# A change to a kernel

A Trainium2 kernel in raw Bass. Each change is traced through the code before it is run; then its result is given, and at the end why.

## The inputs

From the reference program:

~~~python
D_MODEL = 2048
BATCH = 1
SEQ = 256
DEPTH = 1
CHUNK = 64
N_META = 16
Q_BLOCK = 128
N_BRANCH = 2
BRANCH_WIDTH = D_MODEL // 2
HD_A = 128
H_A = BRANCH_WIDTH // HD_A
KV_A = H_A // 2
ROT_A = HD_A // 4
H_IDX = D_MODEL // 128
D_IDX = 64
ROT_IDX = D_IDX // 4
TOPK_MAX = 256
DK_B = 128
H_B = BRANCH_WIDTH // DK_B
DV_B = BRANCH_WIDTH // H_B
ROPE_THETA = 500000.0
EPS = 1e-6
SPLIT_SIZES = (H_A * HD_A, KV_A * HD_A, KV_A * HD_A, BRANCH_WIDTH,
               H_IDX * D_IDX, D_IDX, H_IDX,
               H_B * DK_B, H_B * DK_B, H_B * DV_B, BRANCH_WIDTH,
               N_BRANCH * D_MODEL)
N_IN = sum(SPLIT_SIZES)
GRID_W = 64
HEAD_DIM = 128
N_Q_HEADS = 8
N_KV_HEADS = 2
Q_PER_KV = N_Q_HEADS // N_KV_HEADS
ATTN_W = N_Q_HEADS * HEAD_DIM
KV_W = N_KV_HEADS * HEAD_DIM
ROPE_THETA_2 = 10000.0
HYENA_W = D_MODEL - ATTN_W
HYENA_GROUPS = 8
HYENA_ORDER = 2
SHORT_TAPS = 3
FILTER_EMB = 33
FILTER_HIDDEN = 64
DECAY_TARGET = 1e-2
FAST_DECAY_PCT = 0.3
def setup_inputs(seed=0):
    out = dict(first_inputs(seed))
    for name, value in second_inputs(seed + 1).items():
        if name != "x":
            out[name + "_2"] = value
    return out
def setup_inputs(seed=0):
    import zlib
    import numpy as np
    out = dict(_drawn_inputs(seed))
    spreads = {}
    factors = {'hgrn_lb_logits': 8.0,
     'norm_g': 3.246,
     'q_norm_g': 8.0,
     'k_norm_g': 8.0,
     'idx_k_norm_g': 5.973,
     'hgrn_out_norm_g': 17.35,
     'b_gate_2': 64.0,
     'hy_conv_b_2': 52.792,
     'flt_b1_2': 64.0,
     'flt_b2_2': 64.0,
     'flt_b3_2': 64.0,
     'flt_freq_2': 64.0,
     'q_norm_g_2': 37.091,
     'k_norm_g_2': 28.661,
     'mix_norm_g_2': 2.901,
     'flt_w1_2': 8.0,
     'flt_w2_2': 8.0,
     'flt_w3_2': 8.0,
     'flt_w4_2': 8.0,
     'ffn_norm_g_2': 8.0}
    for name, (base, spread) in spreads.items():
        noise = np.random.default_rng([zlib.crc32(name.encode()), seed]).standard_normal(out[name].shape)
        drawn = base * np.exp(spread * noise) if base else spread * noise
        out[name] = __import__('jax').numpy.asarray(drawn.astype(out[name].dtype))
    for name, factor in factors.items():
        out[name] = (out[name] * factor).astype(out[name].dtype)
    return out
~~~

## The kernel

This version passes the check below. Parts that the changes do not touch are left out, as marked.

~~~python
import math
from contextlib import ExitStack
import numpy as np
import concourse.bass as bass
from concourse import mybir
F32 = mybir.dt.float32
F32R = mybir.dt.float32r
I32 = mybir.dt.int32
ALU = mybir.AluOpType
ACT = mybir.ActivationFunctionType
AX_X = mybir.AxisListType.X
P = 128
D = 2048
T = 256
NT = T // P
META = 16
TM = META + T
KEYS = ((0, 72), (72, 72), (144, 128))
KT = D // P
W = 512
EPS = 1e-6
BW = D // 2
BKT = BW // P
HA, KVA, HD = 8, 4, 128
HI, DI = 16, 64
TOPK = 64
CHUNK = 64
# ... lines 28 to 33 stand in the diff
C_WI, C_QB, C_FB, C_IB, C_ZB, C_GATES = 4160, 4176, 5200, 6224, 7248, 8272
HQ2, HKV2 = 8, 2
U_W = 3 * BW
PROJ2_W = U_W + BW + 2 * HKV2 * HD
FEATS, HID = 33, 64
D_FF = 5632
FKT = D_FF // P
GRID_W = 64
NEG, TAKEN, BIG = -2.0e38, -3.0e38, 1.0e30
ROUND = 12582912.0
PI_1 = 3.140625
PI_2 = float((np.array([math.pi - PI_1], np.float32).view(np.uint32) & np.uint32(0xFFFFF000)).view(np.float32)[0])
PI_3 = float(np.float32(math.pi - PI_1 - PI_2))
def hybrid_layers(nc, a, out):
    ctx = ExitStack()
    with ctx:
        base = 4224
        spot = [base]
        def at(name, shape, dt, offset):
            return nc.alloc_sbuf_tensor_at(name, shape, dt, offset=offset)
        def place(name, shape, dt=F32):
            t = at(name, shape, dt, spot[0])
            spot[0] += -(-4 * int(np.prod(shape[1:])) // 32) * 32
            return t
        raw = place("raw", [P, 4, 4, W])
# ... lines 59 to 66 stand in the diff
        vec_a = place("vec_a", [P, 96])
        vec_b = place("vec_b", [P, 74])
        vec_c = place("vec_c", [P, 37])
        g_q = place("g_q", [P, HD])
        g_k = place("g_k", [P, HD])
        g_i = place("g_i", [P, DI])
        g_o = place("g_o", [P, HD])
        g_q2 = place("g_q2", [P, HD])
        g_k2 = place("g_k2", [P, HD])
        rope_a = place("rope_a", [P, NT, 2, ROT_A // 2])
        rope_am = place("rope_am", [META, 2, ROT_A // 2])
        rope_i = place("rope_i", [P, NT + 1, 2, ROT_I // 2])
        rope_2 = place("rope_2", [P, NT, 2, 2, 32])
        masks_at = spot[0]
        masks = place("masks", [P, LEVELS + 1, P], I32)
        ones = place("ones", [P, 1])
        ms = place("ms", [P, 16])
        rt = place("rt", [P, 16])
        rs = place("rs", [P, 16])
        nw = place("nw", [P, 16])
        rx = place("rx", [P, 4])
        sm = place("sm", [P, 3, 4])
        lb = place("lb", [P, 3, HB])
        feat_sum = place("feat_sum", [P, P])
        w1_hi = place("w1_hi", [P, FEATS + 1], F32R)
        w1_lo = place("w1_lo", [P, FEATS])
        inv_norm = place("inv_norm", [P, BKT])
        top8 = place("top8", [P, 8])
# ... lines 95 to 101 stand in the diff
        rsq = place("rsq", [P, 2, NT, 4])
        gcol = place("gcol", [P, 1])
# ... lines 104 to 118 stand in the diff
        y_at = spot_at(y0, FAR)
        y_hi = at("y_hi", [P, 2, BKT, T], F32R, y_at)
        y_lo = at("y_lo", [P, 2, BKT, T], F32R, y_at + 16 * KB)
        kw_raw = at("kw_raw", [P, KT, DI + HI], F32, y0)
        kw_hi = at("kw_hi", [P, KT, DI + HI], F32R, y0 + 5 * KB)
        kw_lo = at("kw_lo", [P, KT, DI + HI], F32R, y0 + 10 * KB)
        mg = at("mg", [P, KT, META], F32, y0 + 20 * KB)
        kwt = at("kwt", [DI + HI, TM], F32, y0 + 15 * KB)
        sqj = at("sqj", [P, P], F32, y0 + 31 * KB + 512)
        xt = at("xt", [P, NT, D], F32, d0)
        xm = at("xm", [META, D], F32, d0 + 16 * KB)
        junk = at("junk", [P, D], F32, d0 + 32 * KB)
        stage_a = at("stage_a", [96, P], F32, d0 + 40 * KB)
        stage_b = at("stage_b", [74, P], F32, d0 + 41 * KB)
        stage_c = at("stage_c", [37, P], F32, d0 + 42 * KB)
        z = at("z", [P, NT, D], F32, d0)
        sq = at("sq", [P, W], F32, x1_at + 13 * KB)
        v = at("v", [P, len(KEYS), KVA * HD], F32, d0 + 16 * KB)
        fbt = at("fbt", [P, HB, TM], F32, d0 + 21 * KB + 512)
        ib = at("ib", [P, NT, BW], F32, d0 + 30 * KB)
        ibm = at("ibm", [META, BW], F32, d0 + 38 * KB)
        FM_SLOTS = 3
        ibt = at("ibt", [P, FM_SLOTS, TM], F32, d0 + 42 * KB)
# ... lines 142 to 154 stand in the diff
        qt = at("qt", [P, HA, T], F32, a0)
        kt = at("kt", [P, KVA, TM], F32, a0 + 8 * KB)
        qit = at("qit", [P, HI // 2, T], F32, a0 + 14 * KB)
        kit = at("kit", [P, TM], F32, a0 + 22 * KB)
        wi = at("wi", [P, NT, HI], F32, a0 + 24 * KB + 512)
        s0 = a0 + 24 * KB + 640
        score = at("score", [P, NT, TM], F32, s0)
        relu = at("relu", [P, 2, 2 * TM], F32, s0 + 2176)
        logit = at("logit", [P, 2, TM], F32, s0 + 2176)
        silu_a = at("silu_a", [P, BW], F32, a0 + 18 * KB)
        prob = at("prob", [P, 2, TM], F32, s0 + 2 * 2176)
        pt = at("pt", [P, 2, 3, P], F32, a0 + 14 * KB)
        g0 = a0
        forget = at("forget", [P, 4, TM], F32, g0)
        back = at("back", [P, 4, TM], F32, g0 + 4352)
        hkey = at("hkey", [P, 4, TM], F32, g0 + 2 * 4352)
        hq = at("hq", [P, 4, T], F32, g0 + 3 * 4352)
        ql = at("ql", [P, 4, T], F32, g0 + 3 * 4352 + 4096)
# ... lines 173 to 179 left out
        sg = at("sg", [P, 2, NT, W], F32, d0 + 38 * KB)
        sg_early = at("sg_early", [P, 2, 2, NT, W], F32, x1_at)
        mt = at("mt", [P, NT, W], F32, d0 + 46 * KB)
        junk2 = at("junk2", [P, D], F32, h_at)
        x1t = at("x1t", [P, 4, 2, 4, T], F32R, d0)
        filt = at("filt", [P, 2, 4, W], F32, d0 + 60 * KB)
        f_arg = at("f_arg", [P, P], F32, d0)
        f_n = at("f_n", [P, P], F32, d0 + 512)
        f_m = at("f_m", [P, P], F32, d0 + 1024)
        f_r = at("f_r", [P, P], F32, d0 + 1536)
        f_h = at("f_h", [P, P], F32, d0 + 2048)
        f_w2 = at("f_w2", [P, P], F32, d0 + 2560)
        f_w3 = at("f_w3", [P, P], F32, d0 + 3072)
        f_w4 = at("f_w4", [P, 2 * BW], F32, d0 + 4 * KB)
        decay = at("decay", [P, NT, BW], F32, d0 + 12 * KB)
        taps = at("taps", [P, 2, NT, BW], F32, d0 + 20 * KB)
        absd = at("absd", [P, 2, NT, BW], F32, d0 + 36 * KB)
        t_cos = at("t_cos", [P, 2, P], F32, d0 + 76 * KB)
# ... lines 198 to 204 stand in the diff
        uq = at("uq", [P, 2, NT, W], F32, h_at + 8 * KB)
        zt = at("zt", [P, NT, BW], F32, h_at + 8 * KB)
        sq2 = at("sq2", [P, W], F32, h_at + 16 * KB)
        u = at("u", [P, 2, 2, T], F32, d0 + 32 * KB)
        dgm = at("dgm", [P, T], F32, d0 + 46 * KB)
        onesm = at("onesm", [P, P], F32, d0 + 47 * KB)
        ukv = at("ukv", [P, NT, W], F32, d0 + 40 * KB)
        kt2 = at("kt2", [P, HKV2, T], F32, d0 + 44 * KB)
        p2 = at("p2", [P, 2, 2, T], F32, d0 + 46 * KB)
        pt2 = at("pt2", [P, 2, 2, NT, P], F32, d0 + 50 * KB)
        spec = at("spec", [P, 4, W], F32, d0 + 48 * KB)
# ... lines 216 to 222 stand in the diff
        mt2 = at("mt2", [P, 4, T], F32, h_at + 16 * KB)
        hid = at("hid", [P, FKT, T], F32, d0)
        hid_junk = at("hid_junk", [P, D], F32, d0)
        st_at = spot_at(d0 + 76 * KB, FAR)
        st_hi = at("st_hi", [P, 2, 4, T], F32R, d0 + 44 * KB + FAR - PHASE)
        st_lo = at("st_lo", [P, 2, 4, T], F32R, st_at)
        gact = at("gact", [P, 4, T], F32, d0 + 60 * KB)
        hact = at("hact", [P, 4, T], F32, d0 + 64 * KB)
        dg2 = at("dg2", [P, T], F32, d0 + 68 * KB)
        onesq2 = at("onesq2", [P, P], F32, d0 + 70 * KB)
        zf = at("zf", [P, 3, 3, P], F32, x1_at)
        prod = at("prod", [P, 3, P], F32, x1_at + 4608)
        rest = at("rest", [P, 3, P], F32, x1_at + 6144)
        part = at("part", [P, 3, P], F32, x1_at + 7680)
        names = ["total", "shift", "lost", "lost2"]
        gp = {n: at(n, [P, P], F32, x1_at + 9216 + 512 * i) for i, n in enumerate(names)}
        ps = [ctx.enter_context(nc.psum_tensor(f"ps{i}", [P, W], F32)) for i in range(8)]
        def sem(name):
# ... lines 241 to 397 left out
        CHUNK_OF = {c[0]: n for n, c in enumerate(CHUNKS)}
# ... lines 399 to 402 left out
        CHUNKS2 = [U_W, U_W + W, U_W + BW] + [W * i for i in U_ORDER]
# ... lines 404 to 412 left out
        FM = [n for n, c in enumerate(CHUNKS) if c[2]]
# ... lines 414 to 434 left out
        H_BANK = [2 + k % 6 for k in range(KT)]
        IDX_AT = QI_AT[1] + 7
        IDX_UNITS = [(0, list(range(e + 6 * u, min(e + 6 * u + 6, HI), 2))) for u in range(3) for e in range(2)] \
            + [(1, [h]) for h in range(HI)]
# ... lines 439 to 459 left out
        assert HG_AT[0] >= ZB_AT + 4 and TOP_AT[1] + 8 < ATT_AT + 2 * HA and HG_END[1] + 10 <= 8 * Q_P1
# ... lines 461 to 494 left out
        def turned_operand(e):
            def part(w):
                hi, lo = [x1t[:, w // 2, i, 2 * (w % 2):2 * (w % 2) + 2, :] if e in (1, 2)
                          else (hf_hi, hf_lo, mg_hi, mg_lo)[i + 2 * (e == 0)][:, 2 * w:2 * w + 2, :] for i in range(2)]
                rows = [lo[:, x, :] for x in range(2)]
                if w == 0 and e:
                    rows = [x1t_first[x][:, :] if e in (1, 2) else hf_first[:, x, :] for x in range(2)]
                return hi, lo, rows
            return part
        def x1_low(k):
            return x1t_first[k][:, :] if k < 2 else x1t[:, k // 4, 1, k % 4, :]
# ... lines 506 to 515 left out
        def _(sp):
# ... lines 517 to 543 left out
            sp.dma_start(kw_raw[:, :, :], tile_rows(w_in, 0, D, slice(C_KI, C_KI + DI + HI))).then_inc(kw_in, 16)
            def load_halves(q, w, c0):
                for s in range(4):
                    sp.wait_ge(split_lo, 8 * q + 2 * s - 6)
                    sp.dma_start(raw[:, s, :, :].rearrange("p k (e n) -> p (k e) n", e=2),
                                 tile_rows(w, (s % 2) * BW, BW, slice(c0 + (s // 2) * T, c0 + (s // 2) * T + T))
                                 ).then_inc(raw_in[s], 16)
            for q, (c0, width, m) in enumerate(CHUNKS):
# ... lines 552 to 566 left out
            def load_branches2(j):
                for s in range(4):
# ... lines 569 to 571 left out
                    sp.dma_start(raw[:, s, :, :].rearrange("p k (e n) -> p (k e) n", e=2),
                                 tile_rows(w, 0, BW, slice(c0, c0 + T))).then_inc(raw_in[s], 16)
# ... lines 574 to 588 left out
            with sp.Fori(0, D_FF // W) as j:
                for i, w in enumerate((a["w_ffn_gate_2"][0], a["w_ffn_up_2"][0])):
                    for s in range(4):
                        sp.wait_ge(split_lo, 8 * (Q_FFN + i + 2 * j) + 2 * s - 6)
                        sp.dma_start(raw[:, s, :, :].rearrange("p k (e n) -> p (k e) n", e=2),
                                     tile_rows(w, (s // 2) * BW, BW, bass.ds(j * W + (s % 2) * T, T))
# ... lines 595 to 598 left out
            for s in range(4):
                q = Q_DOWN + FKT // 4 - 1
                sp.wait_ge(split_lo, 8 * q + 2 * s - 6)
                sp.dma_start(raw[:, s, :, :].rearrange("p (k e) n -> p k (e n)", e=2),
                             tile_rows(a["w_ffn_down_2"][0], D_FF - 4 * P + (s % 2) * 2 * P, 2 * P,
                                       slice((s // 2) * BW, (s // 2) * BW + BW))).then_inc(raw_in[s], 16)
# ... lines 605 to 611 left out
        def _(pool):
# ... lines 613 to 627 left out
            for half in range(2):
                lo, hi = HID * half, HID * half + HID
                stage_loads.append((stage_c[0:FEATS, lo:hi], a["flt_w1_2"][0]))
                for i, n in enumerate(("flt_b1_2", "flt_b2_2", "flt_b3_2", "flt_freq_2")):
                    stage_loads.append((stage_c[FEATS + i:FEATS + i + 1, lo:hi], a[n]))
            stage_loads.append((stage_g[0:32, :], a["b_gate_2"].rearrange("o (k p) -> (o k) p", p=P)))
            const_loads = [
# ... lines 635 to 640 left out
                (g_i[:, :], a["idx_k_norm_g"].broadcast_to([P, DI])),
# ... lines 642 to 649 left out
            assert len(later_loads) == N_LATER
            assert len(const_loads) == N_CONSTS and len(stage_loads) == N_STAGES
# ... lines 652 to 673 left out
            for g in range(FEATS // 3):
# ... lines 675 to 678 left out
                for n, (o, x, y, op) in enumerate((
# ... lines 680 to 689 left out
                for k in range(3):
                    for n, (o, x, y, op) in enumerate((
# ... lines 692 to 713 left out
        def _(act):
# ... lines 715 to 736 left out
            def keep_h_hi(k):
                act.wait_ge(h_turned, k + 1)
                act.activation(h_hi[:, k, META:TM], ps[H_BANK[k]][:, 0:T], ACT.Copy, scale=vec_a[:, k:k + 1]
# ... lines 740 to 747 left out
            def keep_turned_hi(g):
                for e in range(4):
                    for w, (at_slot, bank) in enumerate(TURNS[e]):
# ... lines 751 to 780 left out
            def keep_chunk(n):
# ... lines 782 to 788 left out
                elif c0 < C_KI:
                    dst = [qi[:, b, c0 - C_QI:c0 - C_QI + W] for b in range(NT)]
                elif c0 < C_FB:
                    dst = [qb[:, b, c0 - C_QB:c0 - C_QB + W] for b in range(NT)]
                elif c0 < C_GATES:
                    dst = [z[:, b, BW + c0 - C_ZB:BW + c0 - C_ZB + W] for b in range(NT)]
# ... lines 795 to 804 left out
                for b, d in enumerate(dst):
                    ins = act.activation(d, ps[3 * (n % 2) + b][:, 0:width], func, scale=rx[:, b:b + 1])
                ins.then_inc(chunk_kept, 1)
            def keep_units(g):
                for n in FM_BACK:
                    c0 = CHUNKS[n][0]
                    for u in range(4):
                        if g == 8 * n + 3 + 4 * (u // 2) + FM_COPY + 2 * (u % 2):
# ... lines 813 to 820 left out
                            to, to_m = {C_KA: (ka, kam), C_IB: (ib, ibm)}[first]
# ... lines 822 to 826 left out
            def squares(heads):
                act.wait_ge(rs_ready, n_roots[0])
                for i, (p, src, col) in enumerate(heads):
# ... lines 830 to 836 left out
            def square_step(g):
# ... lines 838 to 842 left out
                for b in range(NT):
                    if g == KA_AT - 1 + b:
                        act.wait_ge(fm_back, 4)
                        squares([(P, ka[:, b, x * HD:(x + 1) * HD], 4 * b + x) for x in range(KVA)]
                                + [(META, kam[:, x * HD:(x + 1) * HD], 8 + x) for x in range(KVA) if b])
# ... lines 848 to 850 left out
            def attention_step(g):
                for b in range(3):
                    if g == KA_AT + 1 + b:
                        act.wait_ge(rs_ready, n_roots[0])
                        for h in range(KVA):
                            cols = slice(h * HD, (h + 1) * HD)
                            x = kam[:, cols] if b == 2 else ka[:, b, cols]
# ... lines 858 to 860 left out
                for p, e in enumerate(QT_AT):
# ... lines 862 to 864 left out
                for h, e in enumerate(KT_AT):
# ... lines 866 to 896 left out
                for b in range(NT):
                    if g == ZA_AT + 2 * b:
# ... lines 899 to 902 left out
                        act.activation(silu_a[:, :], z[:, b, 0:BW], ACT.Sigmoid).then_inc(za_sig, 1)
                    if g == ZB_AT + 2 * b:
# ... lines 905 to 908 left out
                        act.activation(silu_a[:, :], z[:, b, BW:D], ACT.Sigmoid).then_inc(zb_sig, 1)
            def hgrn_step(g, half):
# ... lines 911 to 932 left out
                for c in range(NT):
                    if e == 7 + 2 * c:
                        act.wait_ge(hb_kept, 2 * half + c + 1)
                        squares([(P, qb[:, c, (4 * half + i) * HD:(4 * half + i + 1) * HD], 4 * c + i) for i in range(4)])
# ... lines 937 to 941 left out
            def branch_step(g):
                if 2 <= g < KT // 2:
                    for k in (2 * g, 2 * g + 1):
                        keep_h_hi(k)
                if g == META_AT + 2:
                    act.wait_ge(meta_stage, 2)
                    act.activation(h_hi[:, :, 0:META], mg[:, :, :], ACT.Copy).then_inc(meta_stage, 1)
# ... lines 949 to 951 left out
                if g == KW_AT + 3:
                    act.wait_ge(kw_stage, 3)
                    act.activation(kwt[:, :], ps[2][0:DI + HI, 0:TM], ACT.Copy).then_inc(kw_stage, 1)
# ... lines 955 to 967 left out
                if g == KWT_AT + 2:
                    act.wait_ge(kw_stage, 5)
                    for i in range(3):
                        p = META if i == 2 else P
                        ins = act.activation(kiw[0:p, i, :], ps[5][0:p, i * (DI + HI):(i + 1) * (DI + HI)],
# ... lines 973 to 982 left out
            def keep_y_hi(g):
                for i, (at_slot, bank) in enumerate(YT):
# ... lines 985 to 988 left out
            for n, (c0, width, m) in enumerate(CHUNKS):
# ... lines 990 to 1041 left out
            def attention2_step(g):
                for i in range(2):
                    for b in range(NT):
                        if g == QN2_AT[i] - 1 + b:
                            squares([(P, uq[:, i, b, x * HD:(x + 1) * HD], 4 * b + x) for x in range(4)])
                    if g == QN2_AT[i]:
                        root(P, 8)
                    if g == QT2_AT[i] + 2:
                        act.wait_ge(qk_turned, i + 1)
                        for p in range(2):
                            x = 4 * i + 2 * p
                            ins = keep_bank(qt2[:, x:x + 2, :].rearrange("p h t -> p (h t)"), 6 + p)
                        ins.then_inc(qk_kept, 1)
                if g == KN2_AT - 1:
                    squares([(P, ukv[:, b, x * HD:(x + 1) * HD], 2 * b + x) for b in range(NT) for x in range(HKV2)])
                if g == KN2_AT:
                    root(P, 4)
                if g == KT2_AT + 2:
                    act.wait_ge(qk_turned, 3)
                    keep_bank(kt2[:, :, :].rearrange("p h t -> p (h t)"), 6).then_inc(qk_kept, 1)
                i, r = divmod(g - ATT2_AT - 7, 3)
# ... lines 1063 to 1069 stand in the diff
                if r == 0 and 0 <= i < 8:
                    act.wait_ge(prob_turned, base_i + i + 1)
                    if i >= 2:
                        act.wait_ge(o_prod, base_i + i - 1)
                    keep_bank(pt2[:, i % 2, :, :, :].rearrange("p h k n -> p (h k n)"),
                              ATT2_BANK[i % 3]).then_inc(pt_kept, 1)
                i, r = divmod(g - ATT2_AT - 2, 3)
                if r == 0 and 0 <= i < 8:
                    act.wait_ge(logit_max, base_i + i + 1)
                    if i >= 2:
                        act.wait_ge(prob_turned, base_i + i - 1)
                    b, h = i // 4, 2 * (i % 4)
                    for x in range(2):
                        c = 2 * (i % 2) + x
                        ins = act.activation(p2[:, i % 2, x, :], ps[ATT2_BANK[i % 3]][:, x * T:(x + 1) * T], ACT.Exp,
                                             bias=sm[:, 0, c:c + 1], scale=rsq[:, h // 4, b, h % 4 + x:h % 4 + x + 1],
                                             accum_out=sm[:, 1, c:c + 1])
                    ins.then_inc(prob_ready, 1)
            def hyena_step(g):
                for v, e in enumerate(U_AT):
# ... lines 1090 to 1107 left out
                if 0 <= w < 4:
                    act.wait_ge(z_turned, 4)
                    for i in (2 * w, 2 * w + 1):
                        act.activation(ut[:, 2 * BKT + i, :], ut[:, 2 * BKT + i, :], ACT.Copy,
                                       scale=vec_a[:, 64 + i:65 + i]).then_inc(z_biased, 1)
                for i in range(4):
                    if g == ZS_AT[i] + 2:
# ... lines 1115 to 1117 left out
                        act.activation(even[:, :], ps[ZS_BANK[i][0]][:, :], ACT.Copy).then_inc(z_even, 1)
# ... lines 1119 to 1187 left out
        def _(dve):
# ... lines 1189 to 1210 left out
            def keep_turned_lo(g):
                for e in range(4):
                    for w, (at_slot, bank) in enumerate(TURNS[e]):
                        if g == at_slot + 2:
                            hi, lo, rows = turned_operand(e)(w)
                            dve.wait_ge(turn_hi, 8 * e + w + 1)
                            if e == 2 and w == 0:
                                for x in range(2):
                                    ins = dve.tensor_tensor(rows[x], merged2[:, x, :], hi[:, x, :].bitcast(F32), ALU.subtract)
                            elif e == 2:
                                ins = dve.tensor_tensor(lo, merged2[:, 2 * w:2 * w + 2, :], hi.bitcast(F32), ALU.subtract)
                            elif e % 2 == 0:
                                ins = dve.tensor_tensor(lo, ps[bank][:, :].rearrange("p (k t) -> p k t", t=T),
                                                        hi.bitcast(F32), ALU.subtract)
                            else:
                                for x in range(2):
                                    c = 16 * (1 + e // 2) + 2 * w + x
                                    ins = dve.scalar_tensor_tensor(rows[x], ps[bank][:, x * T:(x + 1) * T],
                                                                   vec_a[:, c:c + 1], hi[:, x, :].bitcast(F32),
# ... lines 1230 to 1241 left out
            dve.tensor_copy(vec_a[:, 0:KT], ps[1][:, 0:KT]).then_inc(vec_kept, 1)
            dve.wait_ge(vec_kept, 1)
            def keep_h_lo(k):
                dve.wait_ge(h_hi_kept, k + 1)
                dve.scalar_tensor_tensor(h_lo[:, k, META:TM], ps[H_BANK[k]][:, 0:T], vec_a[:, k:k + 1],
                                         h_hi[:, k, META:TM].bitcast(F32), ALU.mult, ALU.subtract).then_inc(h_lo_kept, 1)
# ... lines 1248 to 1280 left out
            kam_h = kam[:, :].rearrange("p (h d) -> p h d", d=HD)
            qi_h = qi[:, :, :].rearrange("p b (h d) -> p b h d", d=DI)
# ... lines 1283 to 1300 left out
            def norm_step(g):
                if g == KI_AT:
                    dve.wait_ge(kw_stage, 6)
                    head_norm(kiw[:, :, 0:DI], P, NT + 1, DI, g_i)
# ... lines 1305 to 1309 left out
                if g == KI_AT + 2:
                    for i in range(2):
                        dve.tensor_copy(ki2[:, :, i, :], kiw[:, :, 0:DI])
                    dve.tensor_scalar(wi[:, :, :], kiw[:, 0:NT, DI:DI + HI], HI ** -0.5 * DI ** -0.5, None,
# ... lines 1314 to 1342 left out
                for b in range(NT):
                    if g == KA_AT + 3 + b:
                        dve.wait_ge(k_scaled, b + 1)
                        rotate_gained(ka_h[:, b, :, :], P, KVA, rope_k[:, b], (k_ready, b + 1))
                if g == KA_AT + 5:
                    dve.wait_ge(k_scaled, 3)
                    rotate_gained(kam_h, META, KVA, rope_km, (k_ready, 3))
            def select_step(g):
                u = g - IDX_AT - 2
                if 0 <= u < len(IDX_UNITS):
# ... lines 1353 to 1355 left out
                    for x, h in enumerate(heads):
                        src = relu[:, u % 2, x * nk:(x + 1) * nk]
                        added = unit_heads_before(u) + x
                        if added % HI == 0:
# ... lines 1360 to 1365 left out
                for b in range(NT):
# ... lines 1367 to 1370 left out
                    if slot == 0:
                        dve.wait_ge(idx_acc, HI * (b + 1))
# ... lines 1373 to 1381 left out
            def softmax_step(g):
# ... lines 1383 to 1405 left out
                for b in range(NT):
                    if g == ZA_AT + 2 * b:
                        dve.wait_ge(za_sig, 2 * b + 1)
                        dve.tensor_tensor(z[:, b, 0:BW], z[:, b, 0:BW], silu_a[:, :], ALU.mult).then_inc(za_sig, 1)
                    if g == OA_AT + b:
                        dve.wait_ge(za_sig, 4)
                        dve.wait_ge(o_kept, NT * HA)
                        dve.tensor_tensor(z[:, b, 0:BW], z[:, b, 0:BW], oa[:, b, :], ALU.mult).then_inc(ya_ready, 1)
                    if g == ZB_AT + 2 * b:
                        dve.wait_ge(zb_sig, 2 * b + 1)
                        dve.tensor_tensor(z[:, b, BW:D], z[:, b, BW:D], silu_a[:, :], ALU.mult).then_inc(zb_sig, 1)
                    if g == ZB_AT + 2 * b + 1:
                        dve.wait_ge(zb_sig, 2 * b + 2)
                        dve.wait_ge(later_in, 16 * N_LATER)
                        zb_h = z[:, b, BW:D].rearrange("p (h d) -> p h d", d=HD)
                        link(dve.tensor_tensor(zb_h, zb_h, g_o[:, :].unsqueeze(1).broadcast_to([P, HB, HD]), ALU.mult))
            def hgrn_step(g, half):
# ... lines 1423 to 1477 left out
                if e >= 8 and r == 1 and lev <= LEVELS:
                    n = 2 ** (lev - 1)
                    lo = 0 if 2 ** lev <= META else META
                    kk = (TM - lo) // (2 * n)
                    f4 = forget[:, :, lo:TM].rearrange("p h (k s n) -> p h k s n", s=2, n=n)
                    b4 = back[:, :, lo:TM].rearrange("p h (k s n) -> p h k s n", s=2, n=n)
# ... lines 1484 to 1501 left out
                for c in range(NT):
                    if e == 6 + 2 * c:
                        dve.wait_ge(hb_prod, 2 * half + c + 1)
                        dve.tensor_copy(qb[:, c, half * W:half * W + W], ps[6 + c][:, :]).then_inc(hb_kept, 1)
                if e == 9:
                    dve.wait_ge(squared, (3 + half + 1) * NT)
                    rstd(P, 8, HD)
                    for c in range(NT):
                        for i in range(4):
                            cols = slice((h0 + i) * HD, (h0 + i + 1) * HD)
                            zz = z[:, c, BW + (h0 + i) * HD:BW + (h0 + i + 1) * HD]
                            ins = dve.scalar_tensor_tensor(zz, qb[:, c, cols], rs[:, 4 * c + i:4 * c + i + 1], zz,
                                                           ALU.mult, ALU.mult)
                    ins.then_inc(y_ready, 1)
            def branch_step(g):
                if 2 <= g < KT // 2:
                    for k in (2 * g, 2 * g + 1):
                        keep_h_lo(k)
                if g == META_AT + 2:
                    dve.wait_ge(meta_stage, 1)
                    dve.tensor_tensor(mg[:, :, :], ps[2][:, 0:KT * META].rearrange("p (k t) -> p k t", t=META),
                                      vec_a[:, 0:KT].unsqueeze(2).broadcast_to([P, KT, META]),
                                      ALU.mult).then_inc(meta_stage, 1)
                if g == META_AT + 3:
                    dve.wait_ge(meta_stage, 3)
                    dve.tensor_tensor(h_lo[:, :, 0:META], mg[:, :, :], h_hi[:, :, 0:META].bitcast(F32),
# ... lines 1528 to 1532 left out
                if g == VEC_AT + 2:
                    for i, (bank, c0, dst, first, n) in enumerate(((6, 0, vec_a, KT, 96), (7, 0, vec_b, 0, 74),
# ... lines 1535 to 1561 left out
                if g == TAB_AT:
                    half = ROT_A // 2
                    for tab, out, gain, p in ((rope_a, rope_q, g_q, P), (rope_a, rope_k, g_k, P)):
                        for j, (cs, gs) in enumerate(((0, 0), (1, 1), (0, 1), (1, 0))):
# ... lines 1566 to 1568 left out
                if g == TAB_AT + 1:
                    half = ROT_A // 2
                    for j, (cs, gs) in enumerate(((0, 0), (1, 1), (0, 1), (1, 0))):
# ... lines 1572 to 1603 left out
            def keep_y_lo(g):
                for i, (at_slot, bank) in enumerate(YT):
# ... lines 1606 to 1611 left out
            for n, (c0, width, m) in enumerate(CHUNKS):
# ... lines 1613 to 1651 left out
            def filter_step(g):
# ... lines 1653 to 1688 left out
                if g == SPEC_AT + 3:
                    for r in range(2):
                        for j, (cs, gs) in enumerate(((0, 0), (1, 1), (0, 1), (1, 0))):
# ... lines 1692 to 1708 left out
                if g == SPEC_AT + 1:
                    dve.wait_ge(f_norm, 1)
                    dve.reciprocal(inv_norm[:, :], ps[2][:, 0:BKT]).then_inc(inv_kept, 1)
# ... lines 1712 to 1762 left out
            def attention2_step(g):
# ... lines 1764 to 1768 left out
                            rstd(P, 8, HD)
                            dve.tensor_scalar(rsq[:, i, :, :], rs[:, 0:8].rearrange("p (b h) -> p b h", b=NT),
                                              float(HD) ** -0.5, None, ALU.mult).then_inc(rsq_ready, 1)
                            dve.wait_ge(rsq_ready, NT + i + 1)
                        if g == QN2_AT[i] + 2 * b + 2:
                            rotate2_gained(x, 4, b, (rot_ready, 2 * i + b + 1))
                for b in range(NT):
                    x = ukv[:, b, 0:HKV2 * HD].rearrange("p (h d) -> p h d", d=HD)
                    if g == KN2_AT + 2 * b:
                        if b == 0:
                            dve.wait_ge(squared, 7 * NT + 1)
                            rstd(P, 4, HD)
                        scale_heads(x, P, HKV2, 2 * b, g_k2)
                    if g == KN2_AT + 2 * b + 1:
                        rotate2(x, HKV2, b, (rot_ready, 4 + b + 1))
                i, r = divmod(g - ATT2_AT - 7, 3)
                if r == 0 and 0 <= i < 8:
                    b, h = i // 4, 2 * (i % 4)
# ... lines 1787 to 1793 stand in the diff
                    c = slice(2 * (i % 2), 2 * (i % 2) + 2)
                    dve.wait_ge(prob_ready, base_i + i + 1)
                    link(dve.reciprocal(sm[:, 2, c], sm[:, 1, c]))
                    dve.tensor_tensor(p2[:, i % 2, :, :], p2[:, i % 2, :, :],
                                      sm[:, 2, c].unsqueeze(2).broadcast_to([P, 2, T]), ALU.mult).then_inc(p2_ready, 1)
                i, r = divmod(g - ATT2_AT - 2, 3)
                if r == 0 and 0 <= i < 8:
                    c = slice(2 * (i % 2), 2 * (i % 2) + 2)
                    dve.wait_ge(logit_prod, base_i + i + 1)
                    link(dve.tensor_reduce(sm[:, 2, c], ps[ATT2_BANK[i % 3]][:, :].rearrange("p (h t) -> p h t", t=T),
                                           AX_X, ALU.max))
                    b, h = i // 4, 2 * (i % 4)
                    dve.scalar_tensor_tensor(sm[:, 0, c], sm[:, 2, c], -1.0, rsq[:, h // 4, b, h % 4:h % 4 + 2],
                                             ALU.mult, ALU.mult).then_inc(logit_max, 1)
            def hyena_step(g):
                if g == ROW2_AT:
                    dve.memset(onesm[:, :], 1.0)
                    for b in range(NT):
                        ins = dve.tensor_scalar(dgm[:, b * P:(b + 1) * P], ident[:, :], rx[:, b:b + 1], None, ALU.mult)
# ... lines 1813 to 1817 left out
                for v, e in enumerate(U_AT):
# ... lines 1819 to 1838 left out
                if g == Z_AT:
                    dve.wait_ge(u_conv, 16)
                    dve.tensor_tensor(ut[:, 2 * BKT:, :], ut[:, 2 * BKT:, :], ut[:, BKT:2 * BKT, :],
                                      ALU.mult).then_inc(z_ready, 1)
                for i in range(4):
                    if g == ZX_AT[i]:
# ... lines 1845 to 1847 left out
                        dve.tensor_tensor(zx[:, part, 0, :], even[:, :], odd, ALU.add)
                        a_, b_ = ((odd, even[:, :]), (even[:, :], odd))[1 - part]
# ... lines 1850 to 1877 left out
                for r in range(4):
                    if g == YH_AT[r] + 4:
# ... lines 1880 to 1885 left out
                        for x in range(2):
                            i = 2 * r + x
                            cols = slice(x * T, (x + 1) * T)
                            dve.scalar_tensor_tensor(tmp[:, cols].rearrange("p (n s) -> p s n", s=2),
                                                     ps[6 + r % 2][:, cols].rearrange("p (s n) -> p s n", s=2),
                                                     inv_norm[:, i:i + 1],
                                                     ut[:, 2 * BKT + i, :].rearrange("p (n s) -> p s n", s=2),
# ... lines 1893 to 2031 left out
        def _(pe):
            def product(dst, left, w_h, w_l, first, last):
                hi, lo = left
                pe.matmul(dst, hi, w_h, start=first, stop=False)
                pe.matmul(dst, hi, w_l, start=False, stop=False)
                return pe.matmul(dst, lo, w_h, start=False, stop=last)
# ... lines 2038 to 2042 left out
            def by_tile(q, h, k0, moving, dsts, last):
                pe.wait_ge(split_hi, 8 * q + h + 1)
                for e in range(4):
                    for x in range(2):
                        w_h = w_hi[:, h % 4, e // 2, (e % 2) * T + x * P:(e % 2) * T + (x + 1) * P]
                        for i, part in enumerate(moving(k0 + e)):
                            pe.matmul(dsts[x], w_h, part, start=(k0 + e == 0 and i == 0), stop=False)
                pe.wait_ge(split_lo, 8 * q + h + 1)
                for e in range(4):
                    for x in range(2):
                        w_l = w_lo[:, h % 4, e // 2, (e % 2) * T + x * P:(e % 2) * T + (x + 1) * P]
                        ins = pe.matmul(dsts[x], w_l, moving(k0 + e)[0], start=False, stop=(k0 + e == last))
                ins.then_inc(half_done, 1)
            def turn_step(g):
                for e, src in enumerate((merged, x1, merged2, x1)):
                    for w, (at_slot, bank) in enumerate(TURNS[e]):
# ... lines 2059 to 2085 left out
            def chunk(q, halves, left, dsts, width=W, step=None, new=None, fresh=False):
                n = 2 * len(halves)
                for x, h in enumerate(halves):
# ... lines 2089 to 2095 left out
                    if first_step:
                        for e in range(2):
                            pe.wait_ge(h_lo_kept, e + 1)
                            pe.wait_ge((first_lo, split_lo)[e], 1)
                            for i, dst in enumerate(dsts):
                                ins = product(dst, left(e, i), w_hi[:, 0, e, 0:width], w_lo[:, 0, e, 0:width],
                                              e == 0, False)
                    else:
                        pe.wait_ge(split_hi, 8 * q + h + 1)
                        for e in range(2):
                            k = 2 * x + e
                            for i, dst in enumerate(dsts):
                                by_high(dst, left(k, i), w_hi[:, h % 4, e, 0:width], k == 0)
                        pe.wait_ge(split_lo, 8 * q + h + 1)
                        for e in range(2):
                            k = 2 * x + e
                            for i, dst in enumerate(dsts):
# ... lines 2113 to 2119 left out
            def h_moving(k):
                return h_hi[:, k, :], h_lo[:, k, :]
            def chunk_fm(q, step):
                for h in range(8):
# ... lines 2124 to 2130 left out
                    by_tile(q, h, 4 * (h % 4), h_moving, [ps[3 * half + x][:, 0:TM] for x in range(2)], KT - 1)
                    step(8 * q + h)
                    turn_step(8 * q + h)
            def turn_units(g):
                for n in FM_BACK:
                    c0 = CHUNKS[n][0]
                    for u in range(4):
                        if g == 8 * n + 3 + 4 * (u // 2) + FM_TURN + 2 * (u % 2):
# ... lines 2139 to 2146 left out
                            if c0 == C_VA:
                                for b, (k, n_k) in enumerate(KEYS):
# ... lines 2149 to 2156 left out
            def h_tile(k, i):
                cols = slice(0, META) if i == 2 else slice(META + i * P, META + (i + 1) * P)
                return h_hi[:, k, cols], h_lo[:, k, cols]
# ... lines 2160 to 2177 left out
            pe.transpose(ps[1][:, 0:KT], stage_a[0:KT, :], ident[0:KT, 0:KT]).then_inc(vec_turned, 1)
# ... lines 2179 to 2183 left out
            def attention_step(g):
# ... lines 2185 to 2192 left out
                for x in range(2):
                    if g == QI_AT[x] + 2:
                        pe.wait_ge(qi_ready, NT * x + NT)
                        pe.wait_ge(qi_kept, 1) if x else pe.wait_ge(rsb_kept, 1)
                        for i in range(4):
                            for b in range(NT):
                                c = (i % 2) * T + b * P
                                ins = pe.transpose(ps[6 + i // 2][:, c:c + P],
                                                   qi[:, b, (4 * x + i) * P:(4 * x + i + 1) * P], ident[:, :])
                        ins.then_inc(qi_turned, 1)
                u = g - IDX_AT
                if 0 <= u < len(IDX_UNITS) and u % 2 == 0:
# ... lines 2205 to 2211 left out
                    for x in range(len(heads)):
                        for e in range(2):
                            h = IDX_UNITS[u + e][1][x]
                            rows = slice(e * DI, e * DI + DI)
# ... lines 2216 to 2219 left out
                for p, at_slot in enumerate(QT_AT):
# ... lines 2221 to 2230 left out
                for h, at_slot in enumerate(KT_AT):
                    if g == at_slot:
# ... lines 2233 to 2240 left out
                        pe.transpose(bank[:, 0:META], kam[:, h * HD:(h + 1) * HD], ident[0:META, 0:META])
# ... lines 2242 to 2246 left out
                if r == 0 and 0 <= i < NT * HA:
# ... lines 2248 to 2251 left out
                    for k, (_k0, n_k) in enumerate(KEYS[0:2 + b]):
# ... lines 2253 to 2255 left out
                if r == 0 and 0 <= i < NT * HA:
                    bank = ps[ATT_BANK[i % 4]]
                    pe.wait_ge(prob_ready, i + 1)
                    for k, (k0, n_k) in enumerate(KEYS[0:2 + i // HA]):
                        ins = pe.transpose(bank[0:n_k, k * P:(k + 1) * P], prob[:, i % 2, k0:k0 + n_k], ident[:, :])
# ... lines 2261 to 2273 left out
            def hgrn_step(g, half):
# ... lines 2275 to 2278 left out
                if e == 4:
# ... lines 2280 to 2284 left out
                    for i in range(2):
                        for x in range(2):
                            for b in range(NT):
                                h = h0 + 2 * i + x
                                ins = pe.transpose(ps[6 + i][:, x * T + b * P:x * T + (b + 1) * P],
                                                   qb[:, b, h * HD:(h + 1) * HD], ident[:, :])
# ... lines 2291 to 2341 left out
            def y_step(g):
                for i, (at_slot, bank) in enumerate(YT):
                    if g == at_slot:
# ... lines 2345 to 2354 left out
                        for e in range(2):
                            k = 2 * (i % 4) + e
                            for b in range(NT):
                                c = (i // 4) * BW + k * P
# ... lines 2359 to 2361 left out
            def branch_step(g):
                y_step(g)
                if g < KT // 2 - 2:
                    for k in (2 * g + 4, 2 * g + 5):
                        turn_h(k)
                if g == META_AT:
                    pe.wait_ge(meta_in, 16)
                    pe.wait_ge(h_lo_kept, KT - 3)
                    for k in range(KT):
# ... lines 2371 to 2373 left out
                if g == KW_AT:
                    pe.wait_ge(kw_stage, 2)
                    pe.wait_ge(meta_stage, 4)
                    for k in range(KT):
                        ins = product(ps[2][0:DI + HI, 0:TM], (kw_hi[:, k, :], kw_lo[:, k, :]), h_hi[:, k, :],
                                      h_lo[:, k, :], k == 0, k == KT - 1)
                    ins.then_inc(kw_stage, 1)
                if g == KWT_AT:
                    pe.wait_ge(kw_stage, 4)
                    pe.wait_ge(vec_kept, 4)
                    n = DI + HI
# ... lines 2385 to 2401 left out
            for n, (c0, width, m) in enumerate(CHUNKS):
# ... lines 2403 to 2411 left out
            def filter_step(g):
# ... lines 2413 to 2430 left out
                if g == SPEC_AT - 1:
# ... lines 2432 to 2434 left out
                    for i in range(BKT):
# ... lines 2436 to 2527 left out
            def hyena_step(g):
# ... lines 2529 to 2532 left out
                if 0 <= w < 4:
# ... lines 2534 to 2537 left out
                    for x in range(4):
                        i = 4 * (w % 2) + x
                        src = ut[:, 2 * BKT + i, :].rearrange("p (n s) -> p s n", s=2)[:, b, :]
# ... lines 2541 to 2556 left out
                            pe.wait_ge(u_conv, 24)
                        if r >= 2:
                            pe.wait_ge(y_done, r - 1)
                        for x in range(2):
                            i = (2 * r + x) % 4
                            for b in range(NT):
                                for part in range(2):
                                    ins = pe.matmul(ps[6 + r % 2][:, x * T + b * P:x * T + (b + 1) * P],
                                                    spec[:, 2 * part + b, i * P:(i + 1) * P],
                                                    (i_cos, i_sin)[part][:, b, :], start=(part == 0), stop=(part == 1))
                        ins.then_inc(yh_prod, 1)
            def chunk_wide(q, h, k0, moving, banks, last, step=None):
                by_tile(q, h, k0, moving, [ps[bank][:, 0:T] for bank in banks], last)
                if step is not None:
                    step(8 * q + h)
                turn_step(8 * q + h)
            def x1_moving(k):
                return x1t[:, k // 4, 0, k % 4, :], x1_low(k)
# ... lines 2575 to 2581 stand in the diff
                    half = h // 4
                    if h % 4 == 0:
                        if c:
                            pe.wait_ge(gate_biased, 2 * c - 1 + half)
                        else:
                            pe.wait_ge(u_turned, 11 + half)
                    chunk_wide(q, h, 4 * (h % 4), x1_moving, (3 * (1 - half), 3 * (1 - half) + 1), KT - 1, branch2_step)
            def branches2(q):
                j = P_QUAD.index(q)
                pe.wait_ge(yh_lo_kept, 4)
                for h in range(8):
                    i, half = h // 4, h // 2 % 2
                    if h % 2 == 0 and 4 * j + h // 2 >= 2:
                        pe.wait_ge(br_half, 4 * j + h // 2 - 1)
                    chunk_wide(q, h, 4 * (h % 2), (yh_moving, ya_moving)[i], ((2, 5), (6, 7))[half], BKT - 1)
            def chunk_u(n, step):
                q, m = Q_PROJ2 + n, n - 3
                for h in range(8):
# ... lines 2600 to 2605 left out
                    by_tile(q, h, 4 * (h % 4), x1_moving, [ps[3 * (1 - half) + x][:, 0:T] for x in range(2)], KT - 1)
# ... lines 2607 to 2629 left out
            def chunk_ff(q, banks, new=None, step=None):
                for h in range(8):
                    if new is not None:
                        turned(new, 2 * (2 * (h // 4) + h % 2) + 1)
                    by_tile(q, h, 8 * (h // 4) + 4 * (h % 2), ht_moving,
                            [ps[banks[2 * (h // 2 % 2) + x]][:, 0:T] for x in range(2)], KT - 1)
# ... lines 2636 to 2695 left out
def constants():
# ... lines 2697 to 2717 left out
    at = np.arange(T, dtype=f)
# ... lines 2719 to 2727 left out
    hi = ((u + np.uint32(0x7FF) + ((u >> np.uint32(12)) & np.uint32(1))) & np.uint32(0xFFFFF000)).view(f)
    parts = np.stack([feats, hi, feats - hi], axis=0)[:, order]
    parts = parts.reshape(3, 2, P, FEATS // 3, 3).transpose(3, 1, 4, 0, 2)
    c["c_features"] = np.ascontiguousarray(parts.reshape(2 * FEATS // 3, 9 * P))
    deltas = np.abs(np.linspace(math.log(1e-2) / 1.5, math.log(1e-2) / 0.3, BW, dtype=f))
# ... lines 2733 to 2758 left out
~~~

## The check

Each version is built for the chip and then run in the instruction-level simulator with its race detector on. The run must end, and the outputs must be finite and agree with the reference within bounds. A version can fail by a data race, a semaphore race, a deadlock, NaN or inf, wrong values, a read of memory that it has not written, or a refusal by the build. The simulator fills memory that was never written with NaN and refuses most reads of bytes that still belong to an earlier tile.

## Change 1, to the kernel above

~~~diff
--- before.py
+++ after.py
@@ -28,6 +28,7 @@
 ROT_A, ROT_I = HD // 4, DI // 4
 THETA_1, THETA_2 = 500000.0, 10000.0
 HB = 8
+H_ROW = 320
 N_FIRST, N_STAGES, N_CONSTS, N_LATER = 2, 19, 7, 5
 LEVELS = 7
 C_QA, C_KA, C_VA, C_ZA, C_QI, C_KI = 0, 1024, 1536, 2048, 3072, 4096
@@ -59,8 +60,8 @@
         w_hi = place("w_hi", [P, 4, 2, W], F32R)
         w_lo = place("w_lo", [P, 4, 2, W], F32R)
         h_at = spot[0]
-        h_hi = place("h_hi", [P, KT, TM], F32R)
-        h_lo = place("h_lo", [P, KT, TM], F32R)
+        h_size = KT * H_ROW * 4
+        spot[0] += 2 * h_size
         x1_at = spot[0]
         x1 = place("x1", [P, NT, D])
         ident = place("ident", [P, P])
@@ -95,7 +96,6 @@
         stage_g = place("stage_g", [P, P])
         vec_g = place("vec_g", [P, 32])
         rsb = place("rsb", [P, TM])
-        rope_at = spot[0]
         rope_q = place("rope_q", [P, NT, 4, ROT_A // 2])
         rope_k = place("rope_k", [P, NT, 4, ROT_A // 2])
         rope_km = place("rope_km", [META, 4, ROT_A // 2])
@@ -104,15 +104,17 @@
         LINE, PHASE, FAR = 256, 64, 128
         def spot_at(x, phase):
             return x + (phase - x) % LINE
+        h_hi, h_lo = (at(f"h_{n}", [P, KT, H_ROW], F32R, spot_at(h_at, PHASE) + i * h_size)[:, :, 0:TM]
+                      for i, n in enumerate(("hi", "lo")))
         d0 = spot[0] + (PHASE - spot[0]) % LINE
         KB = 1024
-        y0 = d0 + 56 * KB
-        assert y0 + 34 * KB <= nc.sbuf_usable_end, (y0 + 34 * KB, nc.sbuf_usable_end)
+        y0 = d0 + 53 * KB + 256
+        assert y0 + 32 * KB + 256 <= nc.sbuf_usable_end, (y0 + 32 * KB, nc.sbuf_usable_end)
         f_at = h_at + (PHASE - h_at) % LINE
         hf_hi = at("hf_hi", [P, KT, T], F32R, f_at)
         hf_lo = at("hf_lo", [P, KT, T], F32R, f_at + 17 * KB)
         hf_first = at("hf_first", [P, 2, T], F32R, spot_at(d0 + 72 * KB, FAR))
-        x1t_first = [at(f"x1t_first{k}", [P, T], F32R, spot_at(x, FAR)) for k, x in enumerate((f_at + 32 * KB, rope_at))]
+        x1t_first = [at(f"x1t_first{k}", [P, T], F32R, spot_at(x, FAR)) for k, x in enumerate((h_at + 38 * KB + 256, d0 + 83 * KB + 512))]
         mg_hi = at("mg_hi", [P, KT, T], F32R, spot_at(f_at, FAR))
         mg_lo = at("mg_lo", [P, KT, T], F32R, spot_at(f_at + 16 * KB, FAR))
         assert f_at + 33 * KB <= x1_at
@@ -142,13 +144,13 @@
         kvt = at("kvt", [P, FM_SLOTS, TM], F32, d0 + 34 * KB)
         dg = at("dg", [P, TM], F32, d0 + 31 * KB)
         onesq = at("onesq", [P, P], F32, d0 + 33 * KB)
-        qb = at("qb", [P, NT, BW], F32, d0 + 46 * KB)
+        qb = at("qb", [P, NT, BW], F32, d0 + 45 * KB + 256)
         qa = at("qa", [P, NT, HA * HD], F32, d0 + 22 * KB)
         oa = at("oa", [P, NT, HA * HD], F32, d0 + 22 * KB)
         ka = at("ka", [P, NT, KVA * HD], F32, d0 + 38 * KB)
-        kam = at("kam", [META, KVA * HD], F32, d0 + 54 * KB)
-        qi = at("qi", [P, NT, HI * DI], F32, d0 + 46 * KB)
-        k0 = d0 + 43 * KB
+        kam = at("kam", [META, KVA * HD], F32, x1_at + 11 * KB)
+        qi = at("qi", [P, NT, HI * DI], F32, d0 + 45 * KB + 256)
+        k0 = d0 + 42 * KB + 512
         kiw = at("kiw", [P, NT + 1, DI + HI], F32, k0)
         ki2 = at("ki2", [P, NT + 1, 2, DI], F32, k0 + 960)
         a0 = y0
@@ -198,7 +200,7 @@
         t_sin = at("t_sin", [P, 2, P], F32, d0 + 78 * KB)
         i_cos = at("i_cos", [P, 2, P], F32, d0 + 56 * KB)
         i_sin = at("i_sin", [P, 2, P], F32, d0 + 58 * KB)
-        even = at("even", [P, W], F32, d0 + 88 * KB)
+        even = at("even", [P, W], F32, h_at + 36 * KB + 256)
         zx = at("zx", [P, 2, 2, W], F32, d0 + 40 * KB)
         ut = at("ut", [P, 3 * BKT, T], F32, h_at)
         qt2 = at("qt2", [P, HQ2, T], F32, h_at)
@@ -216,7 +218,7 @@
         sg2 = at("sg2", [P, 2, 2, NT, W], F32, d0 + 32 * KB)
         ft = at("ft", [P, 2, W], F32, masks_at)
         rope_q2 = at("rope_q2", [P, NT, 2, 4, 32], F32, masks_at)
-        ya_hi = at("ya_hi", [P, BKT, T], F32R, d0 + 80 * KB)
+        ya_hi = [at(f"ya_hi{i}", [P, BKT // 2, T], F32R, x) for i, x in enumerate((d0 + 80 * KB, f_at + 32 * KB))]
         ya_lo = at("ya_lo", [P, BKT, T], F32R, f_at + 24 * KB)
         yh = at("yh", [P, 2, 2, BKT // 2, T], F32R, d0 + 60 * KB)
         merged2 = at("merged2", [P, KT, T], F32, h_at)
@@ -1063,7 +1065,7 @@
                 if r == 0 and 0 <= i < 8:
                     b, h = i // 4, 2 * (i % 4)
                     act.wait_ge(o_prod, base_i + i + 1)
-                    act.activation(ya_hi[:, h:h + 2, b * P:(b + 1) * P],
+                    act.activation(ya_hi[h // 4][:, h % 4:h % 4 + 2, b * P:(b + 1) * P],
                                    ps[ATT2_BANK[i % 3]][:, 0:2 * P].rearrange("p (h t) -> p h t", t=P),
                                    ACT.Copy).then_inc(ya_hi_kept, 1)
                 i, r = divmod(g - ATT2_AT - 5, 3)
@@ -1787,7 +1789,7 @@
                     dve.wait_ge(ya_hi_kept, i + 1)
                     dve.tensor_tensor(ya_lo[:, h:h + 2, b * P:(b + 1) * P],
                                       ps[ATT2_BANK[i % 3]][:, 0:2 * P].rearrange("p (h t) -> p h t", t=P),
-                                      ya_hi[:, h:h + 2, b * P:(b + 1) * P].bitcast(F32),
+                                      ya_hi[h // 4][:, h % 4:h % 4 + 2, b * P:(b + 1) * P].bitcast(F32),
                                       ALU.subtract).then_inc(ya_lo_kept, 1)
                 i, r = divmod(g - ATT2_AT - 3, 3)
                 if r == 0 and 0 <= i < 8:
@@ -2575,7 +2577,7 @@
             def yh_moving(k):
                 return yh[:, k // 4, 0, k % 4, :], yh[:, k // 4, 1, k % 4, :]
             def ya_moving(k):
-                return ya_hi[:, k, :], ya_lo[:, k, :]
+                return ya_hi[k // 4][:, k % 4, :], ya_lo[:, k, :]
             def gate2(q):
                 c = GATE_QUAD.index(q)
                 for h in range(8):
~~~

### Trace

**Step 1. The diff, hunk by hunk.**
- Constants: adds `H_ROW = 320`.
- `h_hi`/`h_lo`: `place` calls replaced by a reservation of 2 × `h_size`. This moves `x1_at` and everything placed after it.
- `rope_at` removed.
- `h_hi`/`h_lo` become `[:, :, 0:TM]` views of 320-wide tensors. `y0` becomes `d0 + 53 KB + 256`, with a new limit assert. Both `x1t_first` tiles move.
- `qb`, `qi`, `k0` move down by 768 or 512 bytes. `kam` goes to `x1_at + 11 KB`.
- `even` goes to `h_at + 36 KB + 256`.
- `ya_hi` splits into two tiles of [P, 4, T].
- One ACT write, one DVE read and one PE read of `ya_hi` are reindexed. No semaphore, wait or bank changes.

**Step 2. Base addresses.** `raw` starts at 4224 and takes 32768. `w_hi` and `w_lo` take 16384 each, so `h_at` = 69760. `h_size` = 16·320·4 = 20480, so `x1_at` = 110720 (before: 104576, growth 6144). The placed tiles from `x1` to `gcol` add 30752, so the spot is 141472. It is 160 modulo 256, giving `d0` = 141632, which is 64 modulo 256.

**Step 3. Does the layout fit?** `y0` = 141632 + 54528 = 196160, and the asserted end is 196160 + 33024 = 229184. The Trainium skill gives 224 KiB active per partition, which is 229376. The passing code already reached 227648, so the 208 KiB figure does not bind here. The exact `usable_end` is not printed; the remaining margin to the active size is 192 bytes. `y_lo` ends at `y0` + 64 + 32 KB, inside `y0` + 32 KB + 256. `sqj` ends at `y0` + 32 KB. `prob` ends at `y0` + 31 KB. No printed tile passes the end.

**Step 4. Do the padded `h` tiles run into `x1`?** `spot_at(h_at, PHASE)` = 69952, so `h_lo` starts at 90432 and its full tensor ends at 110912, which is 192 past `x1_at`. The view stops at column 272 of 320, so the last 48 words (192 bytes) are never touched. The last used byte ends at exactly 110720. The strided rows are ordinary free-dimension steps, legal for matmul, ACT and DVE operands.

**Step 5. Tiles sharing the `h` region in the second layer.** `f_at` = 69952. `ut` is 69760 to 94336. `ya_lo` is 94528 to 102720. `ya_hi[1]` is 102720 to 106816. `even` is 106880 to 108928. `x1t_first[0]` starts at 108928 and ends at 109952, before `x1_at`. These are disjoint. `hf_lo` and `mg_lo` cross `ya_hi[1]`, but they belong to turned operands 3 and 0, after and before this use.

**Step 6. `kam`, `qb`, `qi`, `kiw`.** `gp` ends at `x1_at` + 9216 + 2048 = `x1_at` + 11 KB, where `kam` begins; `kam` ends at 13 KB, where `sq` begins. `sg_early` spans that area, but the lines that time it against `kam` are left out. `qb` ends at 45.25 + 8 = 53.25 KB, exactly `y0`. `ki2` ends at 43520 + 2496 = 46016 from `d0`, below 46336, where `qi` starts. `ibt` ends at 46272, also below it.

**Step 7. New indices of `ya_hi`.** `h` takes 0, 2, 4, 6, so `ya_hi[h // 4][:, h % 4:h % 4 + 2, ...]` covers rows 0–1 and 2–3 of each half. `ya_moving(k)` uses `ya_hi[k // 4][:, k % 4, :]`. For k = 0, 3, 4, 7 the same rows come back. Names and indices agree.

**Step 8. Is `ya_hi[0]` clear of `x1t_first[1]`?** `ya_hi[0]` sits at `d0 + 80 KB` with 4·256·4 = 4096 bytes: offsets 81920 to 86016 from `d0`. `x1t_first[1]` is requested at `d0 + 83 KB + 512`, offset 85504. `spot_at(x, FAR)` adds (128 − 64) = 64, so it covers 85568 to 86592. The two share 448 bytes, 85568 to 86016. In `ya_hi[0]` that is float 912 onward: row 3, tokens 144 to 255. In `x1t_first[1]` it is tokens 0 to 111. Before the change this tile stood at `rope_at`, outside the old `ya_hi`.

**Step 9. Are both alive together?** `x1_low(k)` returns `x1t_first[k]` for k < 2. `x1_moving` passes it to PE in `chunk_u` and in `gate2`, whenever `4 * (h % 4)` is 0, that is at h = 0 and 4 of every such chunk. The attention steps run among those chunks, and `gate2` waits on `u_turned` 11, so its reads of x1 come late. `branches2` needs all of `ya_hi`, and `sg2` holds only 4096 of the 8192 gate floats per partition, so the gates cannot all be done beforehand. Reads of `x1t_first[1]` therefore appear to remain after `ya_hi[0]` is filled. The exact interleaving lines are left out.

**Step 10. Which write hits, and what orders it?** For i = 0 and 4 rows 0–1 are written. For i = 1 (b = 0, h = 2) row 3 gets tokens 0 to 127, below the shared part. For i = 5 (b = 1, h = 2) row 3 gets tokens 128 to 255, and the overlap is hit, at slot `ATT2_AT` + 22. The write waits only `act.wait_ge(o_prod, base_i + i + 1)`. That orders it after PE work up to that product. It then increments `ya_hi_kept`, whose printed waiter is the DVE line for `ya_lo`. PE's next matmuls in `by_tile` wait `split_hi`, `split_lo` and slot conditions, none printed as following this write. A k = 1 read falls every fourth slot, so one might run alongside the ACT write, unless a wait in the left-out lines orders them.

**Step 11. Could a later wait hide the race?** PE later waits on `pt_kept`, which ACT increments after this write, so reads from then on may be ordered. Those reads would take attention output where the low half of x1 belongs, for 112 tokens of one k tile, which is far larger than a low half. There is also a second conflict: the DVE write of `rows[1]` for e = 2 lands in `x1t_first[1]` while the last `branches2` may still read row 3 of `ya_hi[0]`; not all the wait lines there are printed.

**Step 12. Weighing.** The fit, the padded rows, the `h` area sharing and the indices close. The 448-byte overlap does not. Every schedule damages x1's low half if it is read afterwards, giving wrong values at the end. An unordered ACT write against PE reads would be reported earlier, during the run. The forecast is a data race, with wrong values as the alternative if the hidden waits happen to order every access.

Verdict before the run: it fails with a data race (chance of passing: 5 in 100).

### Result

The version read memory that it had not written, or went out of bounds.

~~~text
RuntimeError: Attempt to read data for sbuf tensor x1t_first1_95 (id: 52) accessed memory that's potentially conflicting with
  - ya_hi0_192 (line 54, 
~~~

## Trying a fix

Step 8 found this overlap; steps 9 and 10 gave its timing. The message, cut after `(line 54,`, names a read of `x1t_first1_95` against `ya_hi0_192`. The repair must start `x1t_first[1]` past 86016 from `d0`, at phase `FAR`, below the asserted end.

~~~diff
--- before.py
+++ after.py
@@ -115,5 +115,5 @@
         hf_lo = at("hf_lo", [P, KT, T], F32R, f_at + 17 * KB)
         hf_first = at("hf_first", [P, 2, T], F32R, spot_at(d0 + 72 * KB, FAR))
-        x1t_first = [at(f"x1t_first{k}", [P, T], F32R, spot_at(x, FAR)) for k, x in enumerate((h_at + 38 * KB + 256, d0 + 83 * KB + 512))]
+        x1t_first = [at(f"x1t_first{k}", [P, T], F32R, spot_at(x, FAR)) for k, x in enumerate((h_at + 38 * KB + 256, d0 + 84 * KB))]
         mg_hi = at("mg_hi", [P, KT, T], F32R, spot_at(f_at, FAR))
         mg_lo = at("mg_lo", [P, KT, T], F32R, spot_at(f_at + 16 * KB, FAR))
~~~

The tile now covers 86080 to 87104 from `d0`. It clears `ya_hi[0]`, ending at 86016, meets `st_lo` exactly at 86080, and stays below the asserted end at 87552. It still shares bytes with `y_lo`, whose reads should precede the turning of x1. Left-out tiles or waits could hide another conflict, such as `kam` against `sg_early`, but the named fault closes, so passing is likely. Chance of passing: 88 in 100.

The patched version failed with a data race.

~~~text
RaceCondition: Single-core race (core 0)
WRITE(sqj_105) without proper synchronization with prior op READ(x1t_first1_95) which is PE instruction #4415, but this WRITE is only synchronized with PE instructions through #4407.
Prior Instruction I-12737 :  PE Matmult out=[dt.float32@ps4_set:[[512, 128], [1, 512]]] in=[dt.float32r@w_hi_50_set+512:[[4096, 128], [1, 512]], dt.float32r@x1t_first1_95_set+128:[[256, 128], [1, 128]]] start_tensor_calc=False stop_tensor_calc=False tile_size=(128, 128) tile_position=(0, 0) 
Current Instruction I-2941 : ACT Activation wait:S[rs_ready]>=8 out=[dt.float32@sqj_105_set:[[128, 128], [1, 128]], dt.float32@ms_69_set:[[16, 128], [1, 1]]] in=[dt.float32@uq_178_set:[[2048, 128], [1, 128]], 0, 1, 0] func=ActivationFunctionType.Square  update:S[act_step]++1
~~~

### A second try, on top of the first

The first fault is gone; the patch chose a slot that `sqj` holds. The ACT `Square` write to `sqj_105` is unordered against PE read #4415 of `x1t_first1_95`; the write is synchronized only through #4407. `sqj` starts at `y0 + 31 * KB + 512`, which is 86784 from `d0`, and ends at 87296. `squares` reuses it on `uq` in the second layer. `x1t_first[1]` now covers 86080 to 87104, so 320 bytes are shared. Between `ya_hi[0]`, ending at 86016, and `sqj` only 768 bytes remain, too few for 1024. A repair must open that gap. `x1t_first[1]` returns to 85568 to 86592, and `ya_hi[0]` moves down 512 bytes to 81408 to 85504. Its lower neighbour `t_sin` ends at 80896, so that room is free among the printed tiles of that phase.

~~~diff
--- before.py
+++ after.py
@@ -115,5 +115,5 @@
         hf_lo = at("hf_lo", [P, KT, T], F32R, f_at + 17 * KB)
         hf_first = at("hf_first", [P, 2, T], F32R, spot_at(d0 + 72 * KB, FAR))
-        x1t_first = [at(f"x1t_first{k}", [P, T], F32R, spot_at(x, FAR)) for k, x in enumerate((h_at + 38 * KB + 256, d0 + 84 * KB))]
+        x1t_first = [at(f"x1t_first{k}", [P, T], F32R, spot_at(x, FAR)) for k, x in enumerate((h_at + 38 * KB + 256, d0 + 83 * KB + 512))]
         mg_hi = at("mg_hi", [P, KT, T], F32R, spot_at(f_at, FAR))
         mg_lo = at("mg_lo", [P, KT, T], F32R, spot_at(f_at + 16 * KB, FAR))
@@ -219,5 +219,5 @@
         ft = at("ft", [P, 2, W], F32, masks_at)
         rope_q2 = at("rope_q2", [P, NT, 2, 4, 32], F32, masks_at)
-        ya_hi = [at(f"ya_hi{i}", [P, BKT // 2, T], F32R, x) for i, x in enumerate((d0 + 80 * KB, f_at + 32 * KB))]
+        ya_hi = [at(f"ya_hi{i}", [P, BKT // 2, T], F32R, x) for i, x in enumerate((d0 + 79 * KB + 512, f_at + 32 * KB))]
         ya_lo = at("ya_lo", [P, BKT, T], F32R, f_at + 24 * KB)
         yh = at("yh", [P, 2, 2, BKT // 2, T], F32R, d0 + 60 * KB)
~~~

From `d0` the order is now `t_sin` to 80896, `ya_hi[0]` 81408 to 85504, `x1t_first[1]` 85568 to 86592, `sqj` from 86784: all four are disjoint, and phases are kept. `x1t_first[1]` again shares 448 bytes with `st_lo`, but that tile belongs to the down projection, likely ordered well after the last read. Left-out tiles could still meet the 512 new bytes of `ya_hi[0]`. The first run halted early enough to leave later faults possible. Chance of passing: 87 in 100.

The patched version passed the check.

The run confirms that both reported conflicts are gone; the patched version was not run on a chip. It cures the fault by separating the bytes, adds no waits, and gives up only the requested place of `ya_hi[0]`. Two "must" claims are too strong: moving `ya_hi[0]` leaves `x1t_first[1]` below 86016, and neither try weighed putting `x1t_first[1]` back at its old place over `rope_q`, which would need no gap below `sqj`. With `st_lo`, ending at 86080, it shares 512 bytes, not "448"; the `y_lo` and `st_lo` orderings were guesses at left-out lines.

## Why change 1 failed

The deciding rule is the check's: most reads of bytes that belong to another tile are refused, and this PE matmul's read of `x1t_first[1]` is one of them. Before the change `x1t_first[1]` stood at `rope_at`, outside `ya_hi`, so no order between the two was needed.

The second fault falls under the race rule: a write over bytes that another engine reads needs a wait that covers that read. The first patch brought it in.

A chip (not run) has no such refusal: PE would multiply by attention output where x1's low half belongs. `sg2` holds 4096 floats per partition against 2·2048·2 = 8192 gate values, so, unless a tile not printed holds the rest, some gate reads must follow the fill.

The trace in hindsight. Steps 8 and 9 found the overlap and the pair of tiles. Step 12 chose the wrong outcome: "An unordered ACT write against PE reads would be reported earlier, during the run." It weighed only a race against wrong values. The check states that the simulator "refuses most reads of bytes that still belong to an earlier tile", and the read after the write, which step 11 had already described, is one of these: it stops the run before any value is compared.

Step 10 rested the race on no printed wait following `ya_hi_kept`; absence from the printed lines is not proof that the accesses are unordered, and the run of the change reported no race. The race after the first try concerns another pair and leaves this open. Step 11 also asserts "PE later waits on `pt_kept`", although no printed PE line does so.

The second conflict in step 11, the DVE write of `rows[1]` for e = 2, comes from the same overlap; the patched version does not have it. The addresses of steps 2 to 5 recount correctly.

To carry over. When a change moves fixed-offset tiles, add up each tile's bytes after alignment against every tile alive with it, scratch tiles included, and do so again for a repair. If a tile is read after another has been written over its bytes, and waits order the read after that write, forecast the checker's refusal, which meets most such reads, before wrong values.
